# A change to a kernel

A Trainium2 kernel in Tile. Each change is traced through the code before it is run; then its result is given, and at the end why.

## The inputs

From the reference program:

~~~python
D_MODEL = 1024
BATCH = 1
SEQ = 1024
DEPTH = 1
D_MIX = D_MODEL
CONV_CH = D_MIX // 2
CONV_GROUPS = 8
N_HEADS = 8
HEAD_DIM = 64
ATT_CH = N_HEADS * HEAD_DIM
CONV_WIDTH = 31
GRID_W = 64
MAX_KH = 8
KW = 16
EPS = 1e-6
PROJ_OUT = 3 * CONV_CH + 4 * ATT_CH
kernel_name = "hybrid_conformer_conv_natten_block"
_first_inputs = setup_inputs
_narrow_inputs = setup_inputs
_drawn_inputs = setup_inputs
def setup_inputs(seed: int = 0) -> dict:
    key = jax.random.key(seed)
    ks = jax.random.split(key, 16)
    f32 = jnp.float32
    nrm = lambda k, s: jax.random.normal(k, s, f32)
    return {
        "x": nrm(ks[0], (BATCH, SEQ, D_MODEL)),
        "ln_g": 1.0 + 0.01 * nrm(ks[1], (DEPTH, D_MODEL)),
        "w_in": nrm(ks[2], (DEPTH, D_MODEL, PROJ_OUT)) * D_MODEL ** -0.5,
        "b_in": 0.01 * nrm(ks[3], (DEPTH, PROJ_OUT)),
        "dw_w": nrm(ks[4], (DEPTH, CONV_WIDTH, CONV_CH)) * CONV_WIDTH ** -0.5,
        "dw_b": 0.01 * nrm(ks[5], (DEPTH, CONV_CH)),
        "cln_g": 1.0 + 0.01 * nrm(ks[6], (DEPTH, CONV_CH)),
        "cln_b": 0.01 * nrm(ks[7], (DEPTH, CONV_CH)),
        "pw_w": nrm(ks[8], (DEPTH, CONV_CH, CONV_CH)) * CONV_CH ** -0.5,
        "pw_b": 0.01 * nrm(ks[9], (DEPTH, CONV_CH)),
        "rpb": 0.02 * nrm(ks[10], (DEPTH, N_HEADS, 2 * MAX_KH - 1, 2 * KW - 1)),
        "gn_conv_g": 1.0 + 0.01 * nrm(ks[11], (DEPTH, CONV_CH)),
        "gn_att_g": 1.0 + 0.01 * nrm(ks[12], (DEPTH, ATT_CH)),
        "w_out": nrm(ks[13], (DEPTH, D_MIX, D_MODEL)) * D_MIX ** -0.5,
        "final_g": 1.0 + 0.01 * nrm(ks[14], (D_MODEL,)),
    }
def setup_inputs(seed=0):
    import zlib
    import numpy as np
    out = dict(_first_inputs(seed))
    spreads = {}
    factors = {'ln_g': 5.827,
     'dw_b': 29.293,
     'cln_g': 62.635,
     'cln_b': 64.0,
     'pw_b': 45.797,
     'rpb': 8.0,
     'gn_conv_g': 62.548,
     'gn_att_g': 64.0,
     'final_g': 33.043,
     'b_in': 6.355}
    for name, (base, spread) in spreads.items():
        noise = np.random.default_rng([zlib.crc32(name.encode()), seed]).standard_normal(out[name].shape)
        drawn = base * np.exp(spread * noise) if base else spread * noise
        out[name] = __import__('jax').numpy.asarray(drawn.astype(out[name].dtype))
    for name, factor in factors.items():
        out[name] = (out[name] * factor).astype(out[name].dtype)
    return out
def setup_inputs(seed=0):
    out = dict(_narrow_inputs(seed))
    wider = {'cln_g': 8.97,
     'cln_b': 9.09,
     'pw_b': 8.93,
     'gn_conv_g': 8.89,
     'gn_att_g': 9.11,
     'final_g': 6.47}
    for name, times in wider.items():
        mean = out[name].mean()
        out[name] = (mean + times * (out[name] - mean)).astype(out[name].dtype)
    return out
def setup_inputs(seed=0):
    import zlib
    import numpy as np
    out = dict(_drawn_inputs(seed))
    spreads = {}
    factors = {}
    for name, (base, spread) in spreads.items():
        noise = np.random.default_rng([zlib.crc32(name.encode()), seed]).standard_normal(out[name].shape)
        drawn = base * np.exp(spread * noise) if base else spread * noise
        out[name] = __import__('jax').numpy.asarray(drawn.astype(out[name].dtype))
    for name, factor in factors.items():
        out[name] = (out[name] * factor).astype(out[name].dtype)
    return out
~~~

## The kernel

This version passes the check below. Parts that the changes do not touch are left out, as marked.

~~~python
from contextlib import ExitStack
from functools import partial
import concourse.bass as bass
import concourse.tile as tile
from concourse import mybir
from concourse.masks import make_identity
from concourse._compat import with_exitstack
F32 = mybir.dt.float32
F32R = mybir.dt.float32r
AF = mybir.ActivationFunctionType
ALU = mybir.AluOpType
ENG = mybir.EngineType
PSUM = bass.MemoryType.PSUM
DRAM = bass.MemoryType.DRAM
P = 128
D = 1024
T = 1024
NK = D // P
NT = T // P
C = 512
NC4 = C // P
GW = 64
ROWS = 16
KW = 16
KH = 8
TAPS = 31
EPS = 1e-6
NEG = -1e30
CH_A, CH_B, CH_ZC, CH_Q, CH_K, CH_V, CH_ZA = 0, 4, 8, 12, 16, 20, 24
V_LN, V_BIN, V_DWB, V_CLG, V_CLB, V_GNC, V_GNA, V_N = 0, 8, 36, 40, 44, 48, 52, 56
BLK = [(0, 3, 0), (1, 4, 1), (3, 4, 1), (5, 3, 2)]
BW = [24, 32, 24]
HF = [(0, 11), (4, 12)]
LEAD = "g0 g1 g2 q0 k0".split()
FILL = "g3 q1 k1 q2 k2 q3 a0 k3 a1 a2 c0 c1 c2".split()
N_PW = 16
XB = 2
B1, B4 = "tr", "ln"
KS = 4
PQ = 0.2
KHY = (0, 1)
BV = "pj"
PEL, PEA, PEB, MMO = 0.3, 0.15, 0.15, 0.0025
W_AHEAD = 12
TQ = 0.1
TURN = 0.02
QI = 0.1
LW = 10.9
SQ_DVE = (4,6)
def mk(t, offset, dims):
    return bass.AP(tensor=t.tensor, offset=t.offset + offset, ap=dims)
def size(ap):
    n = 1
    for d in ap.shape[1:]:
        n *= d
    return n
class Ring:
    def __init__(self, clock, n, slack=0.0):
        self.clock, self.free, self.slack = clock, [0.0] * n, slack
    def get(self):
        while not self.free:
            yield self.clock.now + 0.2
        t = min(self.free)
        self.free.remove(t)
        t += self.slack
        if t > self.clock.now:
            yield t
    def put(self, t=None):
        self.free.append(self.clock.now if t is None else t)
class Clock:
    HOP = 0.15
    def __init__(self, nc):
        self.nc, self.now, self.streams, self.q = nc, 0.0, [], {"act": 0.0, "dve": 0.0, "pool": 0.0}
        self.taps = iter(())
        self.jobs = []
    def spawn(self, gen, rank=0):
        i = sum(s[0] <= rank for s in self.streams)
        self.streams.insert(i, [rank, self.now, gen])
    def queue(self, e, cost, after):
        t = max(self.q[e], (self.now if after is None else after) + self.HOP) + cost
        self.q[e] = t
        return t
    def weave(self, done):
        while not done():
            while self.q["dve"] <= self.now + TQ and next(self.taps, None):
                pass
            while self.jobs and self.q["pool"] <= self.now + PQ and self.jobs[0][0] <= self.now + PQ:
                self.jobs.pop(0)[1]()
            s = next((s for s in self.streams if s[1] <= self.now + TURN), None)
            if s is None:
                self.now = min(s[1] for s in self.streams)
                continue
            try:
                t = next(s[2])
                s[1] = self.now if t is None else t
            except StopIteration:
                self.streams.remove(s)
    def mm(self, out, lhsT, rhs, start, stop):
        self.nc.tensor.matmul(out, lhsT=lhsT, rhs=rhs, start=start, stop=stop)
        self.now += max(64, size(out)) / 2400 + MMO
    def tp(self, out, in_, identity):
        self.nc.tensor.transpose(out=out, in_=in_, identity=identity)
        self.now += 0.108
    def act(self, after=None, /, **k):
        ptr = sum(not isinstance(k.get(a, 0.0), float) for a in ("scale", "bias")) + ("accum_out" in k)
        self.nc.scalar.activation(**k)
        return self.queue("act", 0.07 + 0.00084 * size(k["out"]) + 0.09 * ptr, after)
    def dve(self, fn, after=None, rate=1.0, /, **k):
        getattr(self.nc.vector, fn)(**k)
        return self.queue("dve", 0.065 + 0.00106 * rate * size(k.get("out", k.get("in_"))), after)
    def gps(self, fn, cost, after=None, /, **k):
        getattr(self.nc.gpsimd, fn)(**k)
        return self.queue("pool", cost, after)
@with_exitstack
def block(ctx: ExitStack, tc: tile.TileContext, x, vecs, w_in, dw_w, pw_w, pw_b, rpb, w_out, final_g, out):
    nc = tc.nc
    pool = lambda name, bufs, **k: ctx.enter_context(tc.tile_pool(name=name, bufs=bufs, **k))
    const = pool("const", 1)
    hnp = pool("hn", 16)
    wrp = pool("wr", 1)
    whp = pool("wh", 2)
    wlp = pool("wl", 2)
    yp = pool("y", 1)
    big = pool("big", 16)
    att = pool("att", 1)
    sm = pool("small", 4)
    ps = pool("ps", 2, space=PSUM)
    dr = pool("dr", 1, space=DRAM)
    ck = Clock(nc)
    ring = lambda n: Ring(ck, n)
    r_u, r_raw, r_w, r_x, r_uh, r_ul, r_gz, r_y = ring(16), ring(1), ring(2), ring(XB), ring(1), ring(0), ring(1), ring(1)
    r_pt, r_os = ring(2), ring(2)
    bring = lambda n: Ring(ck, n, PEB)
    r_pj, r_s, r_tr, r_o, r_ln = bring(2), bring(2), bring(2), bring(1), bring(1)
    RB, NB = {"pj": r_pj, "s": r_s, "tr": r_tr, "o": r_o, "ln": r_ln}, {"pj": 2, "s": 2, "tr": 2, "o": 1, "ln": 1}
    r_hn, r_hy = ring(0), ring(0)
    def U(name, dt=F32, shape=(P, 1024)):
        return big.tile(list(shape), dt, tag="u", name=name)
    def half_tile(tag, name, dt=F32, bufs=1):
        return att.tile([P, 512], dt, tag=tag, bufs=bufs, name=name)
    X = lambda name: half_tile("x", name, bufs=XB)
    def bank(tag, name, bufs=2):
        return ps.tile([P, 512], F32, tag=tag, bufs=bufs, name=name)
    in_order = tc.manual_schedule(engines={ENG.PE, ENG.Activation, ENG.DVE, ENG.Pool, ENG.SP})
    in_order.__enter__()
    mhalf = const.tile([P, 8], F32, name="mhalf")
    nc.gpsimd.memset(mhalf, -0.5)
    x2 = x[0]
    out2 = out[0]
    warm = const.tile([P, 1], F32, name="warm")
    nc.vector.memset(warm, 0.0)
    nc.scalar.activation(out=warm, in_=warm, func=AF.Tanh)
    ident = const.tile([P, P], F32, name="ident")
    make_identity(nc, ident)
    acc = yp.tile([P, NC4, T], F32, name="acc")
    xt = [U(f"x{t}") for t in range(NT)]
    def xload(t):
        nc.sync.dma_start(out=xt[t], in_=x2[t * P:(t + 1) * P, :])
    of = {"g": (CH_B, CH_A), "q": (CH_Q,), "k": (CH_K, CH_V), "a": (CH_ZA,), "c": (CH_ZC,), "p": ()}
    order = [c + int(f[1:]) for f in LEAD + FILL for c in of[f[0]]] + [CH_ZC + 3, CH_ZA + 3]
    def wraw(n):
        c = order[n]
        raw = wrp.tile([P, NK, P], F32, tag="wr", name=f"wr{c}")
        nc.sync.dma_start(out=raw, in_=w_in[0][:, c * P:(c + 1) * P].rearrange("(k p) n -> p k n", p=P))
        return raw
    def wtiles(n):
        c = order[n]
        return (whp.tile([P, NK, P], F32R, tag="wh", name=f"wh{c}"),
                wlp.tile([P, NK, P], F32R, tag="wl", name=f"wl{c}"))
    for t in range(4):
        xload(t)
    raw0 = wraw(0)
    for t in range(4, NT):
        xload(t)
    land = [4.5, 5.9, 7.4, 8.9, 11.8, 13.3, 14.7, 16.2]
    land_w = LW
    vec = half_tile("uh", "vec")[:V_N, :P]
    nc.scalar.dma_start(out=vec, in_=vecs)
    dwr = half_tile("ul", "dwr")[:TAPS, :C]
    nc.sync.dma_start(out=dwr, in_=dw_w[0])
    pwb = const.tile([P, C], F32, name="pwb")
    nc.sync.dma_start(out=pwb, in_=pw_b[0].partition_broadcast(P))
    cols = const.tile([P, V_N], F32, name="cols")
    pv = bank("tr", "pv")
    nc.tensor.transpose(out=pv[:, :V_N], in_=vec, identity=ident[:V_N, :V_N])
    nc.vector.tensor_copy(out=cols, in_=pv[:, :V_N])
    col = lambda r: cols[:, r:r + 1]
    hcols = const.tile([P, V_N], F32, name="hcols")
    nc.vector.tensor_scalar(out=hcols, in0=cols, scalar1=0.5, scalar2=None, op0=ALU.mult)
    hcol = lambda r: hcols[:, r:r + 1]
    dwc = const.tile([P, NC4, 32], F32, name="dwc")
    def tap_cols():
        yield 19.0
        yield from r_tr.get()
        pd = bank("tr", "pd")
        for c in range(NC4):
            ck.tp(pd[:, c * 32:c * 32 + TAPS], dwr[:, c * P:(c + 1) * P], ident[:TAPS, :TAPS])
        t = ck.dve("tensor_scalar", out=dwc[:, :, :TAPS],
                   in0=pd[:, :NC4 * 32].rearrange("p (c k) -> p c k", k=32)[:, :, :TAPS], scalar1=0.5, scalar2=None,
                   op0=ALU.mult)
        r_tr.put(t)
        r_ul.put(t)
    hi = [hnp.tile([P, T], F32R, tag="hn", name=f"hi{k}") for k in range(NK)]
    lo = [hnp.tile([P, T], F32R, tag="hn", name=f"lo{k}") for k in range(NK)]
    x_ready, hn_ready = {}, {}
    def x_tile(t):
        yield land[t]
        ss = sm.tile([P, 1], F32, tag="ss", name=f"ss{t}")
        rs = sm.tile([P, 1], F32, tag="rs", name=f"rs{t}")
        eng = "dve" if t in SQ_DVE else "act"
        while t >= 4 and ck.q[eng] > ck.now + QI:
            yield ck.now + 0.1
        if t in SQ_DVE:
            e = ck.dve("scalar_tensor_tensor", out=acc[:, t % 4, :], in0=xt[t], scalar=1.0 / 1024.0, in1=xt[t],
                       op0=ALU.mult, op1=ALU.mult, accum_out=ss)
        else:
            e = ck.act(out=acc[:, t % 4, :], in_=xt[t], func=AF.Square, scale=1.0 / 32.0, accum_out=ss)
        yield e
        ck.gps("tensor_scalar", 0.2, e, out=rs, in0=ss, scalar1=EPS, scalar2=None, op0=ALU.add)
        e = ck.gps("tensor_tensor", 0.47, 0.0, out=rs, in0=rs, in1=mhalf[:, :1], op=ALU.pow)
        yield e
        x_ready[t] = ck.dve("tensor_scalar", e, 0.55, out=xt[t], in0=xt[t], scalar1=rs, scalar2=None, op0=ALU.mult)
    def turned(h):
        todo_ = list(range(NK))
        for group in ((("tr", "tr", "s", "s", "o", "ln"),) if h == 0 else ()) + (("tr",), ("s",)) * NK:
            ks, todo_ = todo_[:len(group)], todo_[len(group):]
            pts = []
            for k, tag in zip(ks, group):
                yield from RB[tag].get()
                pts.append((k, tag, bank(tag, f"px{h}_{k}", NB[tag])))
            for j in range(4):
                t = 4 * h + j
                while t not in x_ready:
                    yield ck.now + 0.1
                if x_ready[t] + ck.HOP > ck.now:
                    yield x_ready[t] + ck.HOP
                for k, tag, pt in pts:
                    ck.tp(pt[:, j * P:(j + 1) * P], xt[t][:, k * P:(k + 1) * P], ident)
                    if j == 3:
                        sl = slice(512 * h, 512 * h + 512)
                        e = ck.act(out=hi[k][:, sl], in_=pt, func=AF.Copy, scale=col(V_LN + k))
                        ck.spawn(low(h, k, pt, sl, e, RB[tag]), -1)
            yield
        for _ in range(4):
            r_u.put()
    def all_turned():
        for h in range(2):
            yield from turned(h)
    def low(h, k, pt, sl, t, r):
        yield t
        t = ck.dve("scalar_tensor_tensor", t, out=lo[k][:, sl], in0=pt, scalar=col(V_LN + k),
                   in1=hi[k][:, sl].bitcast(F32), op0=ALU.mult, op1=ALU.subtract)
        r.put(t)
        hn_ready[k, h] = t
    bias = []
    for t in range(3):
        bias.append([const.tile([P, HF[h][1], BW[t]], F32, name=f"bias{t}_{h}") for h in range(2)])
    prob = [[const.tile([P, 4, ROWS, 8], F32, name=f"prob{h}_{a}") for a in range(2)] for h in range(2)]
    for b in sum(bias, []):
        nc.gpsimd.memset(b, NEG)
    for b in sum(prob, []):
        nc.gpsimd.memset(b, 0.0)
    ck.q["pool"] = 5.0
    ready = {}
    def split(raw, whi, wlo, after=None, eng="pool"):
        t = ck.act(after, out=whi, in_=raw, func=AF.Copy)
        k = dict(out=wlo, in0=raw, in1=whi.bitcast(F32), op=ALU.subtract)
        return ck.gps("tensor_tensor", 0.1 + 0.0022 * size(raw), t, **k) if eng == "pool" else ck.dve("tensor_tensor", t, **k)
    def prefetch():
        for n in range(len(order)):
            if n < W_AHEAD or "pw" in state:
                yield from r_raw.get()
                raw, end = (wraw(n), ck.now + 4.0) if n else (raw0, land_w)
                yield from r_w.get()
            else:
                yield from r_w.get()
                yield from r_raw.get()
                raw, end = wraw(n), ck.now + 4.0
            whi, wlo = wtiles(n)
            yield end
            for k0 in range(0, NK, KS):
                kk = slice(k0, k0 + KS)
                t = ck.act(out=whi[:, kk, :], in_=raw[:, kk, :], func=AF.Copy)
                ck.jobs.append((t, partial(low_weight, n, raw, whi, wlo, kk)))
                yield
    def low_weight(n, raw, whi, wlo, kk):
        k = dict(out=wlo[:, kk, :], in0=raw[:, kk, :], in1=whi[:, kk, :].bitcast(F32), op=ALU.subtract)
        t = ck.gps("tensor_tensor", 0.1 + 0.0022 * KS * P, **k)
        ready.setdefault(n, (whi, wlo, []))[2].extend([t] * KS)
        if kk.stop == NK:
            r_raw.put(t)
    def weight(c):
        n = order.index(c)
        while n not in ready:
            yield ck.now + 0.2
        return ready[n]
    def proj(w, h, name, order=None, tag="pj"):
        whi, wlo, wt = w
        sl = slice(512 * h, 512 * h + 512)
        def tok(a):
            return a[:, sl] if order is None else a[:, sl].rearrange(
                "p (r b c) -> p b r c", c=order, b=GW // order)
        yield from RB[tag].get()
        pj = bank(tag, name, NB[tag])
        for k in range(NK):
            while (k, h) not in hn_ready or k >= len(wt):
                yield ck.now + 0.1
            if max(hn_ready[k, h], wt[k]) > ck.now:
                yield max(hn_ready[k, h], wt[k])
            ck.mm(pj, whi[:, k, :], tok(hi[k]), k == 0, False)
            ck.mm(pj, whi[:, k, :], tok(lo[k]), False, False)
            ck.mm(pj, wlo[:, k, :], tok(hi[k]), False, k == NK - 1)
            if k < NK - 1:
                yield
        return pj, sl
    CLS = ((0, 0, 8, False), (4, 0, 11, True), (8, 4, 12, True), (12, 8, 8, False))
    rows = []
    state = {"bias": False}
    def bias_rows():
        yield from r_uh.get()
        rp = half_tile("uh", "rp")[:120, :31]
        nc.sync.dma_start(out=rp, in_=rpb[0].rearrange("h a b -> (h a) b"))
        yield from r_gz.get()
        neg = half_tile("gz", "neg")
        ck.gps("memset", 0.3, ap=neg, constant=NEG)
        yield 19.0
        e = ck.gps("tensor_scalar", 0.2, out=rp, in0=rp, scalar1=8.0, scalar2=None, op0=ALU.mult)
        yield e
        rp8 = dr.tile([8, 15, 31], F32, name="rp8")
        nc.sync.dma_start(out=rp8.rearrange("h a b -> (h a) b"), in_=rp)
        ab = []
        for t in range(3):
            w = BW[t]
            a = dr.tile([8, 16, 15, w], F32, name=f"ab{t}")
            nc.sync.dma_start(out=a.rearrange("h c r w -> (h c) (r w)"), in_=neg[:, :15 * w])
            ab.append(a)
            yield ck.now + 1.0
        yield ck.now + 2.5
        r_uh.put()
        r_gz.put()
        for t, c0, n in ((0, 8, 8), (1, 0, 16), (2, 0, 9)):
            w = BW[t]
            for h in range(8):
                dst = mk(ab[t], ((h * 16 + c0) * 15) * w, [[15 * w + 1, n], [w, 15], [1, 16]])
                src = mk(rp8, h * 15 * 31 + 7, [[0, n], [31, 15], [1, 16]])
                nc.sync.dma_start(out=dst, in_=src)
                yield ck.now + 0.3
        for t, start, cs in ((0, 0, range(8)), (2, 8, range(9, 16))):
            for c in cs:
                nc.sync.dma_start(out=ab[t][:, c, :, start:start + 16], in_=rp8[:, :, 15 - c:31 - c])
                yield ck.now + 0.3
        for t in range(3):
            w = BW[t]
            yield from r_y.get()
            a0 = att.tile([P, 2, 512], F32, tag="ytok", bufs=1, name=f"abn{t}")
            full, part = (a0[:, e, :16 * w].rearrange("p (r c) -> p r c", c=w) for e in range(2))
            nc.sync.dma_start(out=full[:, 1:16, :], in_=ab[t].rearrange("h c r w -> (h c) r w"))
            ck.gps("memset", 0.5, ap=part, constant=NEG)
            yield ck.now + 3.0
            ck.gps("tensor_copy", 0.6, out=part[:, 4:12, :], in_=full[:, 4:12, :])
            rows.append([])
            for r0, k0, n, mid in CLS:
                f = dr.tile([4, 8, 16, n * w], F32, name=f"row{t}_{r0}")
                for r in range(4):
                    o = k0 - (r0 + r) + KH
                    src = (part if mid else full)[:, o:o + n, :]
                    nc.sync.dma_start(out=f[r].rearrange("h c e -> (h c) e"),
                                      in_=src.rearrange("p r c -> p (r c)"))
                    yield ck.now + 0.3
                rows[t].append(f)
            yield ck.now + 2.5
            r_y.put()
        for t in range(3):
            yield from load_bias(0, t)
            state["bias"] = True
    def load_bias(head, t):
        for (r0, k0, n, _), f in zip(CLS, rows[t]):
            hf, rq = divmod(r0, 8)
            k0 -= HF[hf][0]
            nc.sync.dma_start(out=bias[t][hf][16 * rq:16 * rq + 64, k0:k0 + n, :].rearrange("p r c -> p (r c)"),
                              in_=f[:, head])
            yield ck.now + 0.7
    u, conv_end = [], [0.0] * 8
    def taps(j, lo_, hi_):
        t = ck.dve("tensor_scalar", None, 0.5, out=acc[:, j, lo_:hi_], in0=u[j][:, lo_:hi_],
                   scalar1=dwc[:, j, 15:16], scalar2=col(V_DWB + j), op0=ALU.mult, op1=ALU.add)
# ... lines 387 to 398 left out
        if hi_ == T:
            r_u.put(t)
    todo = []
    def all_taps():
        n = 0
        while True:
            live = todo[:2]
            if len(live) > 1 and live[0][0] == NC4 - 1:
                live = live[:1]
            if not live:
                yield False
                continue
            n += 1
            one = live[n % len(live)]
            if next(one[1], None) is None:
                todo.remove(one)
            else:
                yield True
    def glu(j):
        yield from r_u.get()
        uj = U(f"glu{j}")
        sgs, ws = {}, {}
        for e, h in ((0, 0), (1, 0), (0, 1), (1, 1)) if j == 0 else ((0, 0), (0, 1), (1, 0), (1, 1)):
            c = (CH_B, CH_A)[e] + j
            ws[e] = yield from weight(c)
            pj, sl = yield from proj(ws[e], h, f"p{'ba'[e]}{j}_{h}")
            if e == 0:
                yield from r_x.get()
                sgs[h] = X(f"sg{j}_{h}")
                t = ck.act(out=sgs[h], in_=pj, func=AF.Tanh, scale=0.5, bias=hcol(V_BIN + c))
                r_pj.put(t)
            else:
                t = ck.act(out=uj[:, sl], in_=pj, func=AF.Identity, bias=col(V_BIN + c))
                r_pj.put(t)
                ck.spawn(glu_out(j, h, uj, sgs[h], t), -1)
            if h:
                r_w.put()
            yield
    def glu_out(j, h, uj, sg, t):
        yield t
        sl = slice(512 * h, 512 * h + 512)
        t = ck.dve("scalar_tensor_tensor", t, out=uj[:, sl], in0=sg, scalar=1.0, in1=uj[:, sl], op0=ALU.add,
                   op1=ALU.mult)
        r_x.put(t)
        if h:
            u.append(uj)
            for part in ((0, T),) if j < NC4 - 1 else ((0, 512), (512, T)):
                todo.append((j, taps(j, *part)))
    pair = {}
    A, B = slice(0, 64), slice(64, 128)
    def query(i):
        for _ in range(2):
            yield from r_u.get()
        q = [U(f"q{i}_{a}", F32R) for a in range(2)]
        pair[i] = [q, None, None, None, [[], []]]
        wq = yield from weight(CH_Q + i)
        bq = col(V_BIN + CH_Q + i)
        for h in range(2):
            pq, sl = yield from proj(wq, h, f"pq{i}_{h}", 16)
            ck.spawn(q_out(i, q, pq, sl, bq), -1)
            if h:
                r_w.put()
            yield
    def kv(i):
        bk, bv = col(V_BIN + CH_K + i), col(V_BIN + CH_V + i)
        for _ in range(4):
            yield from r_u.get()
# ... lines 466 to 487 left out
    def copy(out, in_):
        nc.sync.dma_start(out=out.bitcast(F32), in_=in_.bitcast(F32))
# ... lines 490 to 524 left out
    def v_out(i, vt, t):
        for _ in range(2):
# ... lines 527 to 530 left out
        for g4 in range(2):
            yield from RB[BV].get()
            pt = ps.tile([P, 4, 2, 64], F32, tag=BV, bufs=NB[BV], name=f"pvt{i}_{g4}")
# ... lines 534 to 543 left out
        pair[i][3] = v, t
    def group_scale(src, ms, sq, sums=None):
        g = sq.rearrange("p (g d) -> p g d", d=64)
        t = ck.act(out=g, in_=src, func=AF.Square, scale=0.125)
# ... lines 548 to 558 left out
    def grid(ap):
        return ap.rearrange("p (r c) -> p r c", c=GW)
    blocks = [(i, a, b) for i in range(4) for a in range(2) for b in range(4)]
    sumss, p_ready, ya, at = {}, {}, {}, [-1]
    def scores(n):
        i, a, b = blocks[n]
        while i not in pair or len(pair[i][4][a]) < 4 or not state["bias"]:
            yield ck.now + 0.2
        q, kh, kl, _, _ = pair[i]
# ... lines 568 to 571 left out
        ks = slice(8 * g0, 8 * g0 + w)
# ... lines 573 to 585 left out
    def softmax(n, sps):
# ... lines 587 to 589 left out
        if b == 0:
            sumss[head] = sm.tile([P, 8], F32, tag="sums", bufs=2, name=f"sums{head}")
        mins = []
        for hf in range(2):
            mx = sm.tile([P, 1], F32, tag="mx", name=f"mx{head}_{b}_{hf}")
# ... lines 595 to 608 left out
    def attention():
        yield from scores(0)
        for n, (i, a, b) in enumerate(blocks):
# ... lines 612 to 619 left out
            if b == 0 and a == 0:
                yield from r_y.get()
                ytok = att.tile([P, 8, 2, 64], F32, tag="ytok", bufs=1, name=f"ytok{i}")
# ... lines 623 to 658 left out
            os_ = att.tile([P, 256], F32, tag="os", bufs=2, name=f"os{head}_{b}")
# ... lines 660 to 673 left out
    def head_out(i, a, ytok, po):
        ms = sm.tile([P, 8], F32, tag="ms", name=f"ams{2 * i + a}")
# ... lines 676 to 700 left out
    def pw_load():
        while at[0] < N_PW:
            yield ck.now + 0.5
        for a in range(2):
# ... lines 705 to 709 left out
            raw = wrp.tile([P, 2, C], F32, tag="wr", name=f"pwr{a}")
# ... lines 711 to 720 left out
    def pointwise(t):
# ... lines 722 to 732 left out
        st = sm.tile([P, 6], F32, tag="st", name=f"st{t}")
        mv = sm.tile([P, 2], F32, tag="mv", name=f"mv{t}")
# ... lines 735 to 741 left out
        rs = sm.tile([P, 1], F32, tag="rs", name=f"lrs{t}")
# ... lines 743 to 757 left out
        th = half_tile("ul", f"th{t}")
# ... lines 759 to 762 left out
        uh, ul = half_tile("uh", f"uh{t}", F32R), half_tile("ul", f"ul{t}", F32R)
# ... lines 764 to 782 left out
        ms = sm.tile([P, 8], F32, tag="ms", name=f"cms{t}")
        y3 = y.rearrange("p (g d) -> p g d", d=64)
        e = yield from group_scale(y3, ms, half_tile("ul", f"csq{t}"))
# ... lines 786 to 797 left out
    def y_ready(c, h):
        if c < CH_Q:
            while any(t not in ln_end for t in range(4 * h, 4 * h + 4)):
                yield ck.now + 0.3
            yield max(ln_end[t] for t in range(4 * h, 4 * h + 4))
            return acc[:, c % 4, :]
        while c - CH_ZA not in ya:
            yield ck.now + 0.3
        y, t = ya[c - CH_ZA]
        yield t
        return y
    def gated(y, pz, c, h, banks):
        yield from r_gz.get()
        th = half_tile("gz", f"gz{c}_{h}")
        t1 = ck.act(out=th, in_=pz, func=AF.Tanh, scale=0.5, bias=hcol(V_BIN + c))
        yield t1
        t = ck.dve("scalar_tensor_tensor", t1, out=y, in0=pz, scalar=col(V_BIN + c), in1=y, op0=ALU.add, op1=ALU.mult)
        banks.put(t)
        t = ck.dve("scalar_tensor_tensor", t, out=y, in0=th, scalar=1.0, in1=y, op0=ALU.add, op1=ALU.mult)
        r_gz.put(t)
        return t
    def gate(c, h):
        wz = yield from weight(c)
        tag = "s" if c == CH_ZC + 2 else "pj"
        pz, sl = yield from proj(wz, h, f"pz{c}_{h}", None, tag)
        if h:
            r_w.put()
        ck.spawn(gate_out(pz, sl, c, h, RB[tag]), -1)
        yield
    def gate_out(pz, sl, c, h, banks):
        y = yield from y_ready(c, h)
        yield from gated(y[:, sl], pz, c, h, banks)
    def work(items):
        does = {"g": glu, "q": query, "k": kv}
        n = 0
        while n < len(items):
            f, i = items[n][0], int(items[n][1:])
            n += 1
            if f == "p":
                while "pw_slots" not in state:
                    yield ck.now + 0.2
            elif f in does:
                yield from does[f](i)
            elif f == "a" or items[n:n + 1] != [f"c{i + 1}"]:
                for h in range(2):
                    yield from gate((CH_ZA if f == "a" else CH_ZC) + i, h)
# ... lines 844 to 848 left out
    def fill():
        yield from work(FILL)
        state["fill"] = True
    def lead():
        yield from work(LEAD)
        ck.spawn(attention(), 1)
        ck.spawn(fill(), 5)
        state["lead"] = True
    del r_u.free[8:]
    ck.taps = all_taps()
    for t in range(NT):
        ck.spawn(x_tile(t), -2 if t < 4 else 1)
    ck.spawn(all_turned(), 0)
    ck.spawn(tap_cols(), -1)
    ck.spawn(prefetch(), -1)
    ck.spawn(bias_rows(), 2)
    ck.spawn(lead(), 5)
    ck.weave(lambda: "lead" in state)
    ck.spawn(pw_load(), 0)
    ck.weave(lambda: "fill" in state and 3 in ya)
    woh, wol, xr, ysp = {}, {}, {}, {}
    K_BIG, r_five, r_xr = 2, ring(5), ring(2)
    raws = []
    def out_raws():
        for k in K_OUT:
            yield from r_five.get()
            yield from r_u.get()
            raws.append((U(f"wor{k}"), max(ck.now, raws[-1][1] - 2.5 if raws else 0) + 4.0))
            nc.sync.dma_start(out=raws[-1][0], in_=w_out[0][k * P:(k + 1) * P, :])
            yield
    def out_weights():
        for n, k in enumerate(K_OUT):
            while len(raws) <= n:
                yield ck.now + 0.2
            raw, land = raws[n]
            r = r_u if n < K_BIG else r_hn
            for _ in range(2):
                yield from r.get()
            if n < K_BIG:
                hi_, lo_ = U(f"woh{k}", F32R), U(f"wol{k}", F32R)
            else:
                hi_, lo_ = (hnp.tile([P, D], F32R, tag="hn", name=f"wo{s}{k}") for s in "hl")
# ... lines 891 to 896 left out
    LATE = (3, 7)
    K_OUT = [k for k in range(NK) if k not in LATE] + list(LATE)
# ... lines 899 to 906 left out
        ws = []
# ... lines 908 to 927 left out
    def split_y(t):
        tsl = slice(t * P, (t + 1) * P)
        if t % 4 < 2:
            yield from r_hy.get()
            yield from r_hy.get()
            yh, yl = (hnp.tile([P, NK, P], F32R, tag="hn", name=f"y{s}{t}") for s in "hl")
# ... lines 934 to 941 left out
    def parts(t, es):
        yh, yl = yts[t]
        for e, src in es:
            a = ck.act(out=yh[:, e, :], in_=src, func=AF.Copy)
            yield a
            a = ck.dve("tensor_tensor", a, out=yl[:, e, :], in0=src, in1=yh[:, e, :].bitcast(F32), op=ALU.subtract)
            for k in range(3) if e == slice(0, 3) else (e,):
                ysp[t, k] = yh, yl, a
    def split_late(t):
        tsl = slice(t * P, (t + 1) * P)
        for e, src in ((3, acc[:, 3, tsl]), (7, ya[3][0][:, tsl])):
            while (e, t // 4) not in last or t not in yts:
                yield ck.now + 0.2
            yield last[e, t // 4]
            yield from parts(t, [(e, src)])
    yts = {}
    def out_tiles():
        for t in range(NT):
            yield from split_y(t)
    def out_late():
        for t in range(NT):
            yield from split_late(t)
    def x_again():
        for t in range(NT):
            yield from r_xr.get()
            yield from r_u.get()
            xr[t] = U(f"xr{t}")
            nc.sync.dma_start(out=xr[t], in_=x2[t * P:(t + 1) * P, :])
    def out_mm(po, t, k, sl):
        while (t, k) not in ysp or k not in woh:
            yield ck.now + 0.1
        yh, yl, a = ysp[t, k]
        yield max(a, woh[k][1])
        ck.mm(po, yh[:, k, :], woh[k][0][:, sl], k == K_OUT[0], False)
        ck.mm(po, yh[:, k, :], wol[k][:, sl], False, False)
        ck.mm(po, yl[:, k, :], woh[k][0][:, sl], False, k == K_OUT[-1])
    def pieces(t):
        ends = (0, 512, 768, 1024) if t == NT - 1 else (0, 512, 1024)
        return [slice(a, b) for a, b in zip(ends, ends[1:])]
    def finish(t, n, sl, po, ss):
        while t not in xr:
# ... lines 983 to 986 left out
        junk = half_tile(("uh", "ul")[n % 2], f"oj{t}_{n}")[:, :size(po)]
# ... lines 988 to 996 left out
        rs = sm.tile([P, 1], F32, tag="rs", name=f"ors{t}")
# ... lines 998 to 1010 left out
    def out_proj():
        tags = ("tr", "tr", "s", "s", "o", "ln", "pj", "pj")
        i = 0
        for ts in ((0, 1), (2,), (3,), (4,), (5,), (6,), (7,)):
            po, ss = {}, {}
            for t in ts:
                ss[t] = sm.tile([P, 3], F32, tag="st", name=f"oss{t}")
# ... lines 1018 to 1031 left out
            else:
                t = ts[0]
                for n, sl in enumerate(pieces(t)):
                    for k in K_OUT:
                        yield from out_mm(po[t, n][0], t, k, sl)
                    ck.spawn(finish(t, n, sl, po[t, n][0], ss[t]), -1)
                    RB[po[t, n][1]].put(ck.now + 1.0)
                    yield
            for t in ts:
                for _ in range(2):
                    (r_hy if t % 4 < 2 else r_u).put()
    fgs = []
    def final_rows():
        yield from r_u.get()
        fgs.append(U("fg"))
        nc.sync.dma_start(out=fgs[0], in_=final_g.partition_broadcast(P))
    state["out"] = -1
    ck.spawn(out_raws(), -1)
    ck.spawn(out_weights(), -1)
    ck.spawn(final_rows(), -1)
    ck.spawn(final_gates(), 5)
    ck.weave(lambda: bool(fgs))
    fg = fgs[0]
    ck.spawn(out_tiles(), 0)
    ck.spawn(out_late(), 0)
    ck.spawn(x_again(), 0)
    ck.spawn(out_proj(), 6)
    ck.weave(lambda: state["out"] == NT - 1 and len(ck.streams) == 0)
    in_order.__exit__(None, None, None)
_VECS = ["ln_g", "b_in", "dw_b", "cln_g", "cln_b", "gn_conv_g", "gn_att_g"]
_INS = ["x", "vecs", "w_in", "dw_w", "pw_w", "pw_b", "rpb", "w_out", "final_g"]
def kernel(**inputs):
    import numpy as np
    import concourse.bacc as bacc
    from concourse.bass_utils import run_bass_kernel_spmd
    nc = bacc.Bacc("TRN2", target_bir_lowering=False, num_devices=1)
    inputs = dict(inputs, vecs=np.concatenate([np.asarray(inputs[n])[0].reshape(-1, P) for n in _VECS]))
    arrays, args = {}, []
    for name in _INS:
        a = np.ascontiguousarray(inputs[name])
        arrays[f"in_{name}"] = a
        args.append(nc.dram_tensor(f"in_{name}", a.shape, mybir.dt.from_np(a.dtype), kind="ExternalInput").ap())
    o = nc.dram_tensor("out_0", (1, T, D), F32, kind="ExternalOutput").ap()
    with tile.TileContext(nc) as tc:
        block(tc, *args, o)
    r = run_bass_kernel_spmd(nc, [arrays], core_ids=[0])
    return r.results[0]["out_0"]
~~~

## The check

Each version is built for the chip and then run in the instruction-level simulator with its race detector on. The run must end, and the outputs must be finite and agree with the reference within bounds. A version can fail by a data race, a semaphore race, a deadlock, NaN or inf, wrong values, a read of memory that it has not written, or a refusal by the build. The simulator fills memory that was never written with NaN and refuses most reads of bytes that still belong to an earlier tile. Tile gives a tile its slot at its first write; tiles of one tag take their slots in the order in which the code first writes them, while other ready work may be reordered; a deadlock over slots is found when the kernel is built.

## Change 1, to the kernel above

~~~diff
--- before.py
+++ after.py
@@ -44,9 +44,7 @@
 W_AHEAD = 12
 TQ = 0.1
 TURN = 0.02
-QI = 0.1
-LW = 10.9
-SQ_DVE = (4,6)
+RAW = ((0, 0), (1, 0), (0, 1))
 def mk(t, offset, dims):
     return bass.AP(tensor=t.tensor, offset=t.offset + offset, ap=dims)
 def size(ap):
@@ -112,7 +110,7 @@
         getattr(self.nc.gpsimd, fn)(**k)
         return self.queue("pool", cost, after)
 @with_exitstack
-def block(ctx: ExitStack, tc: tile.TileContext, x, vecs, w_in, dw_w, pw_w, pw_b, rpb, w_out, final_g, out):
+def block(ctx: ExitStack, tc: tile.TileContext, x, xt, vecs, w_in, taps_w, pw_w, pw_b, rpb, w_out, final_g, out):
     nc = tc.nc
     pool = lambda name, bufs, **k: ctx.enter_context(tc.tile_pool(name=name, bufs=bufs, **k))
     const = pool("const", 1)
@@ -128,7 +126,7 @@
     dr = pool("dr", 1, space=DRAM)
     ck = Clock(nc)
     ring = lambda n: Ring(ck, n)
-    r_u, r_raw, r_w, r_x, r_uh, r_ul, r_gz, r_y = ring(16), ring(1), ring(2), ring(XB), ring(1), ring(0), ring(1), ring(1)
+    r_u, r_raw, r_w, r_x, r_uh, r_ul, r_gz, r_y = ring(16), ring(1), ring(2), ring(XB), ring(1), ring(1), ring(1), ring(1)
     r_pt, r_os = ring(2), ring(2)
     bring = lambda n: Ring(ck, n, PEB)
     r_pj, r_s, r_tr, r_o, r_ln = bring(2), bring(2), bring(2), bring(1), bring(1)
@@ -153,105 +151,104 @@
     ident = const.tile([P, P], F32, name="ident")
     make_identity(nc, ident)
     acc = yp.tile([P, NC4, T], F32, name="acc")
-    xt = [U(f"x{t}") for t in range(NT)]
-    def xload(t):
-        nc.sync.dma_start(out=xt[t], in_=x2[t * P:(t + 1) * P, :])
+    xc = [U(f"xc{k}") for k in range(NK)]
+    def xload(k0, n, h):
+        for k in range(k0, k0 + n):
+            nc.sync.dma_start(out=xc[k][:, 512 * h:512 * h + 512], in_=xt[k][:, 512 * h:512 * h + 512])
+    def tload(t):
+        nc.sync.dma_start(out=acc[:, t % 4, :], in_=x2[t * P:(t + 1) * P, :])
     of = {"g": (CH_B, CH_A), "q": (CH_Q,), "k": (CH_K, CH_V), "a": (CH_ZA,), "c": (CH_ZC,), "p": ()}
     order = [c + int(f[1:]) for f in LEAD + FILL for c in of[f[0]]] + [CH_ZC + 3, CH_ZA + 3]
     def wraw(n):
         c = order[n]
         raw = wrp.tile([P, NK, P], F32, tag="wr", name=f"wr{c}")
-        nc.sync.dma_start(out=raw, in_=w_in[0][:, c * P:(c + 1) * P].rearrange("(k p) n -> p k n", p=P))
+        nc.sync.dma_start(out=raw, in_=w_in[c])
         return raw
     def wtiles(n):
         c = order[n]
         return (whp.tile([P, NK, P], F32R, tag="wh", name=f"wh{c}"),
                 wlp.tile([P, NK, P], F32R, tag="wl", name=f"wl{c}"))
+    cols = const.tile([P, V_N], F32, name="cols")
+    nc.scalar.dma_start(out=cols, in_=vecs)
+    dwc = const.tile([P, NC4, 32], F32, name="dwc")
+    nc.scalar.dma_start(out=dwc, in_=taps_w)
+    raws0 = [wrp.tile([P, NK, P], F32, tag="wr", name=f"wr{order[0]}"), U(f"wr{order[1]}", F32, (P, NK, P))]
+    land, at_ = {}, 0.0
+    def first(key, size, fn, *a):
+        nonlocal at_
+        fn(*a)
+        at_ += size
+        land[key] = 3.0 + 2.9 * at_
+    def wload(n, k0, m):
+        nc.sync.dma_start(out=raws0[n][:, k0:k0 + m, :], in_=w_in[order[n]][:, k0:k0 + m, :])
+    for h in range(2):
+        for k in range(NK):
+            first(("x", k, h), 0.25, xload, k, 1, h)
+            if h == 0 and k in (0, 3):
+                first(("w", 0, (k + 1) // 4), 0.25, wload, 0, 4 * (k // 3), 4)
+        if h == 0:
+            first(("w", 1, 0), 0.5, wload, 1, 0, NK)
     for t in range(4):
-        xload(t)
-    raw0 = wraw(0)
-    for t in range(4, NT):
-        xload(t)
-    land = [4.5, 5.9, 7.4, 8.9, 11.8, 13.3, 14.7, 16.2]
-    land_w = LW
-    vec = half_tile("uh", "vec")[:V_N, :P]
-    nc.scalar.dma_start(out=vec, in_=vecs)
-    dwr = half_tile("ul", "dwr")[:TAPS, :C]
-    nc.sync.dma_start(out=dwr, in_=dw_w[0])
+        first(("t", t), 0.5, tload, t)
     pwb = const.tile([P, C], F32, name="pwb")
     nc.sync.dma_start(out=pwb, in_=pw_b[0].partition_broadcast(P))
-    cols = const.tile([P, V_N], F32, name="cols")
-    pv = bank("tr", "pv")
-    nc.tensor.transpose(out=pv[:, :V_N], in_=vec, identity=ident[:V_N, :V_N])
-    nc.vector.tensor_copy(out=cols, in_=pv[:, :V_N])
     col = lambda r: cols[:, r:r + 1]
     hcols = const.tile([P, V_N], F32, name="hcols")
     nc.vector.tensor_scalar(out=hcols, in0=cols, scalar1=0.5, scalar2=None, op0=ALU.mult)
     hcol = lambda r: hcols[:, r:r + 1]
-    dwc = const.tile([P, NC4, 32], F32, name="dwc")
-    def tap_cols():
-        yield 19.0
-        yield from r_tr.get()
-        pd = bank("tr", "pd")
-        for c in range(NC4):
-            ck.tp(pd[:, c * 32:c * 32 + TAPS], dwr[:, c * P:(c + 1) * P], ident[:TAPS, :TAPS])
-        t = ck.dve("tensor_scalar", out=dwc[:, :, :TAPS],
-                   in0=pd[:, :NC4 * 32].rearrange("p (c k) -> p c k", k=32)[:, :, :TAPS], scalar1=0.5, scalar2=None,
-                   op0=ALU.mult)
-        r_tr.put(t)
-        r_ul.put(t)
+    nc.vector.tensor_scalar(out=dwc, in0=dwc, scalar1=0.5, scalar2=None, op0=ALU.mult)
     hi = [hnp.tile([P, T], F32R, tag="hn", name=f"hi{k}") for k in range(NK)]
     lo = [hnp.tile([P, T], F32R, tag="hn", name=f"lo{k}") for k in range(NK)]
-    x_ready, hn_ready = {}, {}
-    def x_tile(t):
-        yield land[t]
-        ss = sm.tile([P, 1], F32, tag="ss", name=f"ss{t}")
-        rs = sm.tile([P, 1], F32, tag="rs", name=f"rs{t}")
-        eng = "dve" if t in SQ_DVE else "act"
-        while t >= 4 and ck.q[eng] > ck.now + QI:
-            yield ck.now + 0.1
-        if t in SQ_DVE:
-            e = ck.dve("scalar_tensor_tensor", out=acc[:, t % 4, :], in0=xt[t], scalar=1.0 / 1024.0, in1=xt[t],
-                       op0=ALU.mult, op1=ALU.mult, accum_out=ss)
-        else:
-            e = ck.act(out=acc[:, t % 4, :], in_=xt[t], func=AF.Square, scale=1.0 / 32.0, accum_out=ss)
-        yield e
-        ck.gps("tensor_scalar", 0.2, e, out=rs, in0=ss, scalar1=EPS, scalar2=None, op0=ALU.add)
-        e = ck.gps("tensor_tensor", 0.47, 0.0, out=rs, in0=rs, in1=mhalf[:, :1], op=ALU.pow)
-        yield e
-        x_ready[t] = ck.dve("tensor_scalar", e, 0.55, out=xt[t], in0=xt[t], scalar1=rs, scalar2=None, op0=ALU.mult)
-    def turned(h):
-        todo_ = list(range(NK))
-        for group in ((("tr", "tr", "s", "s", "o", "ln"),) if h == 0 else ()) + (("tr",), ("s",)) * NK:
-            ks, todo_ = todo_[:len(group)], todo_[len(group):]
-            pts = []
-            for k, tag in zip(ks, group):
-                yield from RB[tag].get()
-                pts.append((k, tag, bank(tag, f"px{h}_{k}", NB[tag])))
+    raw_ready, hn_ready, rs_ready, raw_done = {}, {}, {}, {}
+    rsb = U("rsb")
+    def x_raw(k, h):
+        yield land["x", k, h]
+        sl = slice(512 * h, 512 * h + 512)
+        t = ck.act(out=hi[k][:, sl], in_=xc[k][:, sl], func=AF.Copy, scale=col(V_LN + k))
+        yield t
+        raw_ready[k, h] = ck.dve("scalar_tensor_tensor", t, out=lo[k][:, sl], in0=xc[k][:, sl], scalar=col(V_LN + k),
+                                 in1=hi[k][:, sl].bitcast(F32), op0=ALU.mult, op1=ALU.subtract)
+    def stats():
+        for h in range(2):
+            tag = ("o", "ln")[h]
+            yield from RB[tag].get()
+            pb = bank(tag, f"rsb{h}", NB[tag])
             for j in range(4):
                 t = 4 * h + j
-                while t not in x_ready:
-                    yield ck.now + 0.1
-                if x_ready[t] + ck.HOP > ck.now:
-                    yield x_ready[t] + ck.HOP
-                for k, tag, pt in pts:
-                    ck.tp(pt[:, j * P:(j + 1) * P], xt[t][:, k * P:(k + 1) * P], ident)
-                    if j == 3:
-                        sl = slice(512 * h, 512 * h + 512)
-                        e = ck.act(out=hi[k][:, sl], in_=pt, func=AF.Copy, scale=col(V_LN + k))
-                        ck.spawn(low(h, k, pt, sl, e, RB[tag]), -1)
+                yield land["t", t]
+                ss = sm.tile([P, 1], F32, tag="ss", name=f"ss{t}")
+                rs = sm.tile([P, 1], F32, tag="rs", name=f"rs{t}")
+                e = ck.act(out=acc[:, j, :], in_=acc[:, j, :], func=AF.Square, scale=1.0 / 32.0, accum_out=ss)
+                if h == 0:
+                    tload(t + 4)
+                    land["t", t + 4] = max(land.get(("t", t + 3), 0.0), e + 3.0) + 1.5
+                yield e
+                ck.gps("tensor_scalar", 0.25, e, out=rs, in0=ss, scalar1=EPS, scalar2=None, op0=ALU.add)
+                e = ck.gps("tensor_tensor", 0.57, 0.0, out=rs, in0=rs, in1=mhalf[:, :1], op=ALU.pow)
+                yield e + PEA
+                ck.tp(pb[:, j * P:(j + 1) * P], rs.broadcast_to([P, P]), ident)
+            e = ck.act(out=rsb[:, 512 * h:512 * h + 512], in_=pb, func=AF.Copy)
+            RB[tag].put(e)
+            rs_ready[h] = e
+    def normalise(h):
+        while h not in raw_done or h not in rs_ready:
+            yield ck.now + 0.1
+        yield rs_ready[h]
+        sl = slice(512 * h, 512 * h + 512)
+        for k in range(NK):
+            t = ck.dve("scalar_tensor_tensor", out=xc[k][:, sl], in0=xc[k][:, sl], scalar=col(V_LN + k), in1=rsb[:, sl],
+                       op0=ALU.mult, op1=ALU.mult)
+            ck.spawn(split_x(k, h, sl, t), -1)
             yield
-        for _ in range(4):
-            r_u.put()
-    def all_turned():
-        for h in range(2):
-            yield from turned(h)
-    def low(h, k, pt, sl, t, r):
-        yield t
-        t = ck.dve("scalar_tensor_tensor", t, out=lo[k][:, sl], in0=pt, scalar=col(V_LN + k),
-                   in1=hi[k][:, sl].bitcast(F32), op0=ALU.mult, op1=ALU.subtract)
-        r.put(t)
+    def split_x(k, h, sl, t):
+        yield t
+        t = ck.act(t, out=hi[k][:, sl], in_=xc[k][:, sl], func=AF.Copy)
+        yield t
+        q = dict(out=lo[k][:, sl], in0=xc[k][:, sl], in1=hi[k][:, sl].bitcast(F32), op=ALU.subtract)
+        t = ck.gps("tensor_tensor", 1.4, t, **q) if k % 2 else ck.dve("tensor_tensor", t, **q)
         hn_ready[k, h] = t
+        if h:
+            r_u.put(t)
     bias = []
     for t in range(3):
         bias.append([const.tile([P, HF[h][1], BW[t]], F32, name=f"bias{t}_{h}") for h in range(2)])
@@ -260,7 +257,7 @@
         nc.gpsimd.memset(b, NEG)
     for b in sum(prob, []):
         nc.gpsimd.memset(b, 0.0)
-    ck.q["pool"] = 5.0
+    ck.q["pool"] = 5.2
     ready = {}
     def split(raw, whi, wlo, after=None, eng="pool"):
         t = ck.act(after, out=whi, in_=raw, func=AF.Copy)
@@ -269,8 +266,9 @@
     def prefetch():
         for n in range(len(order)):
             if n < W_AHEAD or "pw" in state:
-                yield from r_raw.get()
-                raw, end = (wraw(n), ck.now + 4.0) if n else (raw0, land_w)
+                if n > 1:
+                    yield from r_raw.get()
+                raw, end = (wraw(n), ck.now + 4.0) if n > 1 else (raws0[n], 0.0)
                 yield from r_w.get()
             else:
                 yield from r_w.get()
@@ -280,6 +278,8 @@
             yield end
             for k0 in range(0, NK, KS):
                 kk = slice(k0, k0 + KS)
+                if n < 2:
+                    yield land["w", n, 0 if n else k0 // 4]
                 t = ck.act(out=whi[:, kk, :], in_=raw[:, kk, :], func=AF.Copy)
                 ck.jobs.append((t, partial(low_weight, n, raw, whi, wlo, kk)))
                 yield
@@ -288,13 +288,13 @@
         t = ck.gps("tensor_tensor", 0.1 + 0.0022 * KS * P, **k)
         ready.setdefault(n, (whi, wlo, []))[2].extend([t] * KS)
         if kk.stop == NK:
-            r_raw.put(t)
+            (r_u if n == 1 else r_raw).put(t)
     def weight(c):
         n = order.index(c)
         while n not in ready:
             yield ck.now + 0.2
         return ready[n]
-    def proj(w, h, name, order=None, tag="pj"):
+    def proj(w, h, name, order=None, tag="pj", x_ready=hn_ready):
         whi, wlo, wt = w
         sl = slice(512 * h, 512 * h + 512)
         def tok(a):
@@ -303,10 +303,10 @@
         yield from RB[tag].get()
         pj = bank(tag, name, NB[tag])
         for k in range(NK):
-            while (k, h) not in hn_ready or k >= len(wt):
+            while (k, h) not in x_ready or k >= len(wt):
                 yield ck.now + 0.1
-            if max(hn_ready[k, h], wt[k]) > ck.now:
-                yield max(hn_ready[k, h], wt[k])
+            if max(x_ready[k, h], wt[k]) > ck.now:
+                yield max(x_ready[k, h], wt[k])
             ck.mm(pj, whi[:, k, :], tok(hi[k]), k == 0, False)
             ck.mm(pj, whi[:, k, :], tok(lo[k]), False, False)
             ck.mm(pj, wlo[:, k, :], tok(hi[k]), False, k == NK - 1)
@@ -421,20 +421,50 @@
         for e, h in ((0, 0), (1, 0), (0, 1), (1, 1)) if j == 0 else ((0, 0), (0, 1), (1, 0), (1, 1)):
             c = (CH_B, CH_A)[e] + j
             ws[e] = yield from weight(c)
-            pj, sl = yield from proj(ws[e], h, f"p{'ba'[e]}{j}_{h}")
-            if e == 0:
-                yield from r_x.get()
-                sgs[h] = X(f"sg{j}_{h}")
-                t = ck.act(out=sgs[h], in_=pj, func=AF.Tanh, scale=0.5, bias=hcol(V_BIN + c))
-                r_pj.put(t)
+            if (e, j) in RAW:
+                tag = ("pj", "s", "tr")[h if j == 0 else 2]
+                pj, sl = yield from proj(ws[e], h, f"p{'ba'[e]}{j}_{h}", None, tag, raw_ready)
+                if (e, j) == RAW[-1]:
+                    raw_done[h] = True
+                ck.spawn((raw_a if e else raw_b)(j, h, c, uj, sgs, pj, sl, RB[tag]), -1)
             else:
-                t = ck.act(out=uj[:, sl], in_=pj, func=AF.Identity, bias=col(V_BIN + c))
-                r_pj.put(t)
-                ck.spawn(glu_out(j, h, uj, sgs[h], t), -1)
+                pj, sl = yield from proj(ws[e], h, f"p{'ba'[e]}{j}_{h}")
+                if e == 0:
+                    yield from r_x.get()
+                    sgs[h] = X(f"sg{j}_{h}")
+                    t = ck.act(out=sgs[h], in_=pj, func=AF.Tanh, scale=0.5, bias=hcol(V_BIN + c))
+                    r_pj.put(t)
+                else:
+                    t = ck.act(out=uj[:, sl], in_=pj, func=AF.Identity, bias=col(V_BIN + c))
+                    r_pj.put(t)
+                    ck.spawn(glu_out(j, h, uj, sgs, t), -1)
             if h:
                 r_w.put()
             yield
-    def glu_out(j, h, uj, sg, t):
+    def raw_b(j, h, c, uj, sgs, pj, sl, banks):
+        while h not in rs_ready:
+            yield ck.now + 0.1
+        yield rs_ready[h]
+        yield from r_x.get()
+        sg = X(f"sg{j}_{h}")
+        t = ck.dve("tensor_tensor", out=sg, in0=pj, in1=rsb[:, sl], op=ALU.mult)
+        banks.put(t)
+        yield t
+        ck.act(t, out=sg, in_=sg, func=AF.Tanh, scale=0.5, bias=hcol(V_BIN + c))
+        sgs[h] = sg
+    def raw_a(j, h, c, uj, sgs, pj, sl, banks):
+        while h not in rs_ready:
+            yield ck.now + 0.1
+        yield rs_ready[h]
+        t = ck.dve("tensor_tensor", out=uj[:, sl], in0=pj, in1=rsb[:, sl], op=ALU.mult)
+        banks.put(t)
+        yield t
+        t = ck.act(t, out=uj[:, sl], in_=uj[:, sl], func=AF.Identity, bias=col(V_BIN + c))
+        yield from glu_out(j, h, uj, sgs, t)
+    def glu_out(j, h, uj, sgs, t):
+        while h not in sgs:
+            yield ck.now + 0.1
+        sg = sgs[h]
         yield t
         sl = slice(512 * h, 512 * h + 512)
         t = ck.dve("scalar_tensor_tensor", t, out=uj[:, sl], in0=sg, scalar=1.0, in1=uj[:, sl], op0=ALU.add,
@@ -854,12 +884,13 @@
         ck.spawn(attention(), 1)
         ck.spawn(fill(), 5)
         state["lead"] = True
-    del r_u.free[8:]
+    del r_u.free[6:]
     ck.taps = all_taps()
-    for t in range(NT):
-        ck.spawn(x_tile(t), -2 if t < 4 else 1)
-    ck.spawn(all_turned(), 0)
-    ck.spawn(tap_cols(), -1)
+    for h in range(2):
+        for k in range(NK):
+            ck.spawn(x_raw(k, h), -2)
+        ck.spawn(normalise(h), -1)
+    ck.spawn(stats(), -1)
     ck.spawn(prefetch(), -1)
     ck.spawn(bias_rows(), 2)
     ck.spawn(lead(), 5)
@@ -1059,13 +1090,19 @@
     ck.weave(lambda: state["out"] == NT - 1 and len(ck.streams) == 0)
     in_order.__exit__(None, None, None)
 _VECS = ["ln_g", "b_in", "dw_b", "cln_g", "cln_b", "gn_conv_g", "gn_att_g"]
-_INS = ["x", "vecs", "w_in", "dw_w", "pw_w", "pw_b", "rpb", "w_out", "final_g"]
+_INS = ["x", "xt", "vecs", "w_in", "taps", "pw_w", "pw_b", "rpb", "w_out", "final_g"]
 def kernel(**inputs):
     import numpy as np
     import concourse.bacc as bacc
     from concourse.bass_utils import run_bass_kernel_spmd
     nc = bacc.Bacc("TRN2", target_bir_lowering=False, num_devices=1)
-    inputs = dict(inputs, vecs=np.concatenate([np.asarray(inputs[n])[0].reshape(-1, P) for n in _VECS]))
+    a = {n: np.asarray(v) for n, v in inputs.items()}
+    inputs = dict(
+        a,
+        xt=a["x"][0].T.reshape(NK, P, T),
+        vecs=np.concatenate([a[n][0].reshape(-1, P) for n in _VECS]).T,
+        w_in=a["w_in"][0].reshape(NK, P, -1, P).transpose(2, 1, 0, 3),
+        taps=np.pad(a["dw_w"][0], ((0, 1), (0, 0))).reshape(32, NC4, P).transpose(2, 1, 0))
     arrays, args = {}, []
     for name in _INS:
         a = np.ascontiguousarray(inputs[name])
~~~

### Trace

1. The diff, in order.
 - Constants: `QI`, `LW`, `SQ_DVE` go and `RAW` arrives.
 - Signature: `xt` and `taps_w` become DRAM operands, and `r_ul` becomes `ring(1)`.
 - Loads: eight `xc` tiles, one weight tile and `rsb`, all tag "u"; `tload` fills `acc`; `cols` and `dwc` load directly.
 - `x_tile`, `turned`, `low` and `tap_cols` go; `x_raw`, `stats`, `normalise` and `split_x` replace them, with PSUM tags "o" and "ln".
 - `prefetch` and `low_weight` change the tokens of `r_raw` and `r_u`.
 - `proj` takes `x_ready`; `glu` gains `raw_a` and `raw_b` (tags "pj", "s", "tr", "x").
 - `r_u.free[6:]` is deleted, and the host arrays are rearranged.

2. Host layouts. `vecs` is (56,128) transposed to (128,56), matching `cols`. `w_in` becomes (8,128,28,128), then (28,128,8,128), so `w_in[c]` is [p,k,n], as the old rearrange gave. `taps` is padded to 32 rows, reshaped to (32,4,128) and transposed to (128,4,32), matching `dwc`; the zero pad means all 32 columns are written before the in-place multiply by 0.5. `xt` is (8,128,1024), so `xt[k]` holds channels by tokens. `np.ascontiguousarray` in the loop makes each contiguous. These agree.

3. Are the removed tiles still awaited? `vec` and `dwr` used tags "uh" and "ul". `r_ul` started with no token because `tap_cols` put it; it now starts with one, and nobody else waits on that put. `hcols` reads `cols` after its DMA, an edge Tile tracks.

4. The row statistic. `tload(t)` writes `acc[:, t%4, :]` for t=0..3. `stats` squares in place with `accum_out=ss`, then `tload(t + 4)` is traced after that ACT instruction, so the write-after-read has an edge. Scale 1/32 squared gives the mean over 1024. Pool adds EPS and raises to -0.5. `ck.tp(pb[...], rs.broadcast_to([P, P]), ident)` transposes a matrix whose row p is rs[p]; every output row therefore holds rs by token. The operand is fp32 in SBUF with a zero step, and the output is 128 columns of one fp32 bank; four fill 2 KiB. Nothing accumulates across them. ACT copies the bank into `rsb`. Could taps write `acc` too early? `todo` fills only after `glu_out` with h=1, which needs `rs_ready[1]`, set after the last square. No.

5. Raw projections. `x_raw` writes hi = g·x rounded and lo = g·x − hi. Projections (0,0), (1,0), (0,1) use these, then multiply by `rsb`: linear, so (Wgx)·rs is the old value. The tanh gets scale 0.5 and `hcol`, and `raw_a` adds the full bias. DVE reads one PSUM input and one SBUF input, within the limit of one PSUM tensor that the Trainium skill's PSUM page gives.

6. Can banks run out before `rs_ready`? b0 h0 and a0 h0 take both "pj"; b0 h1 and a0 h1 take both "s"; b1 h0 and h1 take both "tr". `stats` uses "o" and "ln". Eight banks, no wait between them.

7. When does `hi` change meaning? `normalise(h)` waits for `raw_done[h]`, set after the b1 projection of half h is emitted. glu(0) runs wholly before glu(1), so all raw projections of that half are traced earlier; the overwrites of hi and lo by `split_x` are ordered after those reads. a1 and every later `proj` call use `hn_ready`, set only after lo is rewritten. `xc` is multiplied by gain and `rsb` once per half, after `x_raw` of that half, since `raw_done` needs `raw_ready`.

8. The "x" tokens (2). `raw_b` for b0 h0 and b1 h0 may hold both. b0 h0 is released by the glu_out of a0 h0, which needs only `sgs[0]` and a bank already filled. b0 h1 then takes that token, and so on; b1 h0 waits for a1 h0, whose "pj" banks were put by `raw_b`/`raw_a`. `glu_out` spins until `sgs[h]`, which is set after the tanh is traced, so it reads no unwritten bytes. The chain drains.

9. The "u" slots: 8 `xc`, `wr` for n=1, and `rsb` make 10, leaving 6 tokens. `low_weight` returns one for n=1 and `split_x` returns 8 at h=1, so 15 of 16 circulate; `rsb` never comes back. glu(0..1) need 2 tokens before the `xc` return. Later demand falls partly in omitted lines (kv, head_out, out_weights); the printed final phase shows fg 1, two xr, four woh/wol, four y tiles: 11, plus transient raws capped by `r_five`. The attention outputs' holding is not printed. Nothing printed shows 15 too few.

10. The "wr" slot. n=0 no longer takes an `r_raw` token, yet `(r_u if n == 1 else r_raw).put(t)` puts one for n=0. The ring then holds 2 tokens for one slot. Is that a race? Tile assigns the slot at first write after the old tile's release, so wr of n=3 waits for the Pool reads of n=2 even where its DMA is emitted first. It is only a blocked SP queue. Does that block make a cycle? `wraw(3)` is emitted right after the ACT copies of n=2; `low_weight(2)` follows on Pool within a few microseconds. A cycle needs a Pool instruction before it that needs an SP DMA after `wraw(3)`. tload(4) comes at about 19 (land t0 = 3 + 2.9·5.5 = 18.95), and its Pool work after t=0..3, past 24; `low_weight(2)` is out by then.

11. The same question in a later trip: in `bias_rows`, `full` is a DMA on SP and its Pool `tensor_copy` is emitted 3.0 later. A cycle needs `wraw(n+1)` just before `full` and the last `low_weight(n)` held back over 3.0. Jobs are issued ahead of streams once Pool is within 0.2, each costs about 1.2, and competing `split_x` pieces cost 1.4. A delay that long is possible but needs a coincidence; three chances exist. The pw_load use of this slot is not printed. This remains the open risk.

12. Early loads. `raws0[0]` has two DMAs, k 0..3 and 4..7; keys ("w",0,0) and ("w",0,1) match `k0 // 4`, and n=1 uses ("w",1,0). `raws0[1]` in "u" is 8·128 = 1024 floats, the same size. Reads wait on their DMAs by Tile's edges, whatever `land` estimates.

13. Names. `x_ready` survives only as a parameter of `proj`, defaulting to `hn_ready`, defined earlier. `at_` is nonlocal of `block`. `split_x` on Pool uses only SBUF operands, fp32 in and float32r out, the form `low_weight` has.

14. Weighing: arithmetic, banks and rewrites of hi/lo hold. The riskiest new access is the overwrite of hi by `split_x`, closed by `while h not in raw_done or h not in rs_ready`. The surplus `r_raw` token and the unreturned `rsb` token leave some chance of a deadlock, not shown by the printed lines. The forecast is a pass.

Verdict before the run: it passes the check (chance of passing: 72 in 100).

### Result

The version deadlocked.

~~~text
DeadlockException: Deadlock detected!
Tile pwr0_2550 (needed by I-2551, InstDMACopy from kernel.py::741) is waiting for a slot of tag 'wr' of pool 'wr' (bufs=1); all of that tag's slots are held by wr24_2529.
Tile pz24_0_2638 (needed by I-2639, InstMatmult from kernel.py::97) is waiting for a slot of tag 'pj' of pool 'ps' (bufs=2); all of that tag's slots are held by pq3_0_2556, pq3_1_2597.
If the tiles on a line above must be live at the same time, raise bufs= for their tag or give some of them another tag.
  line 1112, in kernel: with tile.TileContext(nc) as tc:
~~~

## Trying a fix

Step 10 found the surplus `r_raw` token, and step 11 left its use by `pw_load` open: `pwr0_2550` was likely traced on it while `wr24_2529` held the only 'wr' slot. `pz24_0_2638` waits likely downstream. Tile n=0 must take the token that `low_weight` returns.

~~~diff
--- before.py
+++ after.py
@@ -267,5 +267,5 @@
         for n in range(len(order)):
             if n < W_AHEAD or "pw" in state:
-                if n > 1:
+                if n != 1:
                     yield from r_raw.get()
                 raw, end = (wraw(n), ck.now + 4.0) if n > 1 else (raws0[n], 0.0)
~~~

The one `r_raw` token now covers n=0 and returns with its last Pool subtraction, so n=2 and the likely `r_raw` request in `pw_load` follow the release of the previous 'wr' tile. Tile n=1 stays outside, on its `r_u` token. The token is free at time 0, so n=0 starts as before. The new emission order and the 15 circulating 'u' tokens remain risks, as does a later fault that the deadlock hid; a pass is likelier. Chance of passing: 80 in 100.

The patched version passed the check.

The run confirms that the surplus `r_raw` token brought about the deadlock. It does not show which edge held "pj" or closed the cycle, and the patched version was not run on a chip. That `pw_load` takes the token, and that `pz24_0_2638` waits downstream, were guesses at left-out lines. The patch cures the fault and gives up only the early issue of loads that had no free slot. The token of `rsb` could still be returned.

## Why change 1 failed

The rule comes from the code and the message: engines listed in `manual_schedule` keep the written order, so a DMA that waits for a slot holds back every later one on its queue. That wait is a deadlock when the release of the slot, through any engine, depends on something behind the DMA. A ring with no more tokens than its tag has slots keeps each load behind the traced reads that free its slot, provided that the token is put after the last of them is traced, as in `low_weight`. A surplus token takes that order away. Before the change, n=0 took the token that its last `low_weight` put back, so `ring(1)` matched `pool("wr", 1)`.

On a chip. The build stops while the instructions are being ordered, so no program exists and nothing reaches a chip.

The trace in hindsight. Step 10 found the surplus token and then set it aside: "It is only a blocked SP queue." It tested n=3 alone, and step 11 tested only the `full` load in `bias_rows`, saying that a delay long enough "needs a coincidence".

Step 10 also looked for the cycle through Pool alone: "A cycle needs a Pool instruction before it". That fits `wraw(3)`, which is traced after the ACT copies of n=2. `pw_load` is a separate stream, so its load may be traced before the ACT copies of the tile that holds the slot, and a cycle can then run through ACT as well.

Step 11 named `pw_load` but set it aside as not printed, though `raw = wrp.tile([P, 2, C], F32, tag="wr", name=f"pwr{a}")` is printed and shows a second user of the slot. The `else` branch of `prefetch`, which waits on `r_w` first, shows when a token can lie idle. Step 14's pass therefore rested on an open count.

Step 14's second suspicion, the unreturned `rsb` token that step 9 counted, is untouched by the repair, and the patched version passes.

To carry over. When a change lets one trip skip a `get` on a token ring, check that the same trip also skips its `put`. If tokens then exceed the slots of the tag, trace every user of that tag on an in-order queue, not only the loop that was edited.
